# A change to a kernel

A Trainium2 kernel in Tile for eight cores. Each change is traced through the code before it is run; then its result is given, and at the end why.

## The inputs

From the reference program:

~~~python
D_MODEL = 1024
BATCH = 1
SEQ = 1024
DEPTH = 1
MEM_LEN = 256
CONV_CH = D_MODEL
CONV_K = 31
DIFF_HEADS = D_MODEL // 128
DIFF_HEAD_DIM = 64
DIFF_V_DIM = 2 * DIFF_HEAD_DIM
DIFF_WIDTH = DIFF_HEADS * DIFF_V_DIM
X_HEADS = 4
X_HEAD_DIM = D_MODEL // X_HEADS
X_WIDTH = X_HEADS * X_HEAD_DIM
N_BRANCH = 3
Q_BLOCK = 128
IN_SIZES = (
    2 * CONV_CH,
    CONV_CH,
    DIFF_WIDTH,
    DIFF_WIDTH,
    DIFF_WIDTH,
    DIFF_WIDTH,
    X_WIDTH,
    X_WIDTH,
    N_BRANCH * D_MODEL,
)
IN_COLS = sum(IN_SIZES)
IN_SPLITS = tuple(int(c) for c in np.cumsum(IN_SIZES)[:-1])
kernel_name = "hybrid_conformer_diffattn_memxattn_gated"
_drawn_inputs = setup_float32
def setup_float32(seed: int = 0) -> dict:
    key = jax.random.key(0)
    ks = jax.random.split(key, 24)
    f32 = jnp.float32
    L, D = DEPTH, D_MODEL
    def nrm(k, shape, scale):
        return jax.random.normal(k, shape, f32) * scale
    def gain(k, shape):
        return 1.0 + 0.05 * jax.random.normal(k, shape, f32)
    return {
        "x": jax.random.normal(ks[0], (BATCH, SEQ, D), f32),
        "mem": jax.random.normal(ks[1], (BATCH, MEM_LEN, D), f32),
        "norm_g": gain(ks[2], (L, D)),
        "mem_norm_g": gain(ks[3], (L, D)),
        "w_in": nrm(ks[4], (L, D, IN_COLS), D ** -0.5),
        "conv_dw": nrm(ks[5], (L, CONV_K, CONV_CH), CONV_K ** -0.5),
        "conv_dw_b": nrm(ks[6], (L, CONV_CH), 0.02),
        "conv_ln_g": gain(ks[7], (L, CONV_CH)),
        "conv_ln_b": nrm(ks[8], (L, CONV_CH), 0.02),
        "w_conv_proj": nrm(ks[9], (L, CONV_CH, D), CONV_CH ** -0.5),
        "diff_qn_g": gain(ks[10], (L, DIFF_HEAD_DIM)),
        "diff_kn_g": gain(ks[11], (L, DIFF_HEAD_DIM)),
        "lambda_q1": nrm(ks[12], (L, DIFF_HEAD_DIM), 0.1),
        "lambda_k1": nrm(ks[13], (L, DIFF_HEAD_DIM), 0.1),
        "lambda_q2": nrm(ks[14], (L, DIFF_HEAD_DIM), 0.1),
        "lambda_k2": nrm(ks[15], (L, DIFF_HEAD_DIM), 0.1),
        "diff_subln_g": gain(ks[16], (L, DIFF_V_DIM)),
        "w_diff_proj": nrm(ks[17], (L, DIFF_WIDTH, D), DIFF_WIDTH ** -0.5),
        "w_mem_kv": nrm(ks[18], (L, D, 2 * X_WIDTH), D ** -0.5),
        "x_qn_g": gain(ks[19], (L, X_HEAD_DIM)),
        "x_kn_g": gain(ks[20], (L, X_HEAD_DIM)),
        "w_x_proj": nrm(ks[21], (L, X_WIDTH, D), X_WIDTH ** -0.5),
        "w_out": nrm(ks[22], (L, D, D), D ** -0.5),
    }
def setup_float32(seed=0):
    import zlib
    import numpy as np
    out = dict(_drawn_inputs(seed))
    spreads = {}
    factors = {'mem_norm_g': 8.0,
     'conv_dw_b': 7.5,
     'conv_ln_g': 15.86,
     'conv_ln_b': 41.654,
     'diff_qn_g': 4.55,
     'diff_kn_g': 4.884,
     'lambda_q1': 3.276,
     'lambda_q2': 200.0,
     'diff_subln_g': 13.503,
     'x_qn_g': 8.0,
     'x_kn_g': 8.0}
    for name, (base, spread) in spreads.items():
        noise = np.random.default_rng([zlib.crc32(name.encode()), seed]).standard_normal(out[name].shape)
        drawn = base * np.exp(spread * noise) if base else spread * noise
        out[name] = __import__('jax').numpy.asarray(drawn.astype(out[name].dtype))
    for name, factor in factors.items():
        out[name] = (out[name] * factor).astype(out[name].dtype)
    return out
def setup_inputs():
    return {k: jnp.asarray(v).astype(jnp.bfloat16) for k, v in setup_float32(0).items()}
~~~

## The kernel

This version passes the check below.

~~~python
import numpy as np
import concourse.bass as bass
from concourse import mybir
BF = mybir.dt.bfloat16
F32 = mybir.dt.float32
H16 = mybir.dt.float16
AF = mybir.ActivationFunctionType
OP = mybir.AluOpType
AX = mybir.AxisListType
G8 = ("core_a", "core_b", "hbm")
GROUPS = [list(range(8))]
SET_N = "natural_log_exp_and_others"
SET_S = "silu_and_others"
def input_shard_spec():
    return {
        "conv_dw": (None, None, G8),
        "conv_dw_b": (None, G8),
    }
def kernel(tc, ins, outs):
    nc = tc.nc
    out = outs[0]
    ds = bass.ds
    slopes = nc.inline_tensor(
        np.repeat((2.0 ** -np.arange(1, 9)).astype(np.float32)[:, None], 128, 1), name="slopes"
    )
    with (
        tc.sbuf_pool(name="persist", bufs=1) as P,
        tc.sbuf_pool(name="work", bufs=2) as W,
        tc.psum_pool(name="psum", bufs=1) as PS,
        tc.manual_schedule(),
    ):
        def mm(dt=F32):
            return PS.tile([128, 512] if dt == F32 else [128, 1024], dt, name="mm", tag="mm", bufs=3)
        def big(dt=F32):
            return PS.tile([128, 1024] if dt == F32 else [128, 2048], dt, name="s", tag="s", bufs=2)
        pid = nc.sync.partition_id()
        hoff = (pid // 2) * 256
        c128 = pid * 128
        pe_half = nc.tensor.partition_id() % 2
        hT = P.tile([128, 2, 8, 8, 64], H16, name="hT", tag="hT")
        cin = P.tile([128, 8, 2, 128], BF, name="cin")
        xin = P.tile([128, 8, 2, 64], BF, name="xin")
        din = P.tile([128, 8, 128], BF, name="din")
        xo = P.tile([128, 1024], BF, name="xo")
        xrows = ins["x"][0].rearrange("(h t) f -> h t f", h=2)
        for h in range(2):
            nc.sync.dma_start(out=xo[64 * h:64 * h + 64], in_=xrows[h, ds(pid * 64, 64)])
        memn = P.tile([128, 2, 1024], BF, name="memn", tag="e4", bufs=2)
        nc.sync.dma_start(out=memn[:], in_=ins["mem"][0].rearrange("(b p) f -> p b f", p=128))
        win = ins["w_in"][0].rearrange("(k p) c -> p k c", p=128)
        wkv = ins["w_mem_kv"][0].rearrange("(k p) c -> p k c", p=128)
        def load_w(name, src, width=128):
            t = P.tile([128, 8, width], BF, name=name, tag=f"w{width}", bufs=7 if width == 128 else 3)
            nc.sync.dma_start(out=t[:], in_=src)
            return t
        wxk = load_w("wxk", wkv[:, :, ds(hoff, 256)], 256)
        wxv = load_w("wxv", wkv[:, :, ds(1024 + hoff, 256)], 256)
        wb = load_w("wb", win[:, :, ds(1024 + c128, 128)])
        slope = P.tile([128, 1], F32, name="slope")
        nc.sync.dma_start(out=slope[:], in_=slopes[ds(pid, 1), :].rearrange("a p -> p a"))
        ident = P.tile([128, 128], BF, name="ident")
        nc.gpsimd.memset(ident[:], 1.0)
        nc.gpsimd.affine_select(out=ident[:], in_=ident[:], compare_op=OP.is_equal, fill=0.0, base=0,
                                pattern=[[-1, 128]], channel_multiplier=1)
        idh = P.tile([128, 128], H16, name="idh")
        nc.gpsimd.tensor_copy(idh[:], ident[:])
        eps6 = P.tile([128, 1], F32, name="eps6")
        nc.gpsimd.memset(eps6[:], 1e-6)
        eps5 = P.tile([128, 1], F32, name="eps5")
        nc.gpsimd.memset(eps5[:], 1e-5)
        vec = P.tile([128, 72], F32, name="vec")
        cols = {}
        def col(key):
            return vec[:, cols[key][0]:cols[key][0] + cols[key][1]]
        def vrows(specs, base):
            n = sum(k for _, _, k, _ in specs)
            t = P.tile([n, 128], BF, name=f"vr{base}")
            r0 = 0
            for eng, key, k, srcs in specs:
                w = 128 // len(srcs)
                for j, src in enumerate(srcs):
                    eng.dma_start(out=t[r0:r0 + k, w * j:w * j + w], in_=src)
                cols[key] = (base + r0, k)
                r0 += k
            return t, n
        def vk(key):
            return [ins[key][0].rearrange("(k p) -> k p", p=128)]
        vrA, nA = vrows([(nc.scalar, "norm_g", 8, vk("norm_g")), (nc.scalar, "mem_norm_g", 8, vk("mem_norm_g")),
                         (nc.scalar, "x_kn_g", 2, vk("x_kn_g"))], 0)
        nc.scalar.preload_act_table_set(SET_N)
        vrB, nB = vrows([(nc.scalar, "conv_dw", 31, [ins["conv_dw"][0]]), (nc.scalar, "conv_dw_b", 1, vk("conv_dw_b")),
                         (nc.gpsimd, "conv_ln_g", 8, vk("conv_ln_g")), (nc.gpsimd, "conv_ln_b", 8, vk("conv_ln_b")),
                         (nc.gpsimd, "x_qn_g", 2, vk("x_qn_g")), (nc.gpsimd, "diff_subln_g", 1, vk("diff_subln_g")),
                         (nc.gpsimd, "diff_qn_g", 1, [ins["diff_qn_g"][:]] * 2),
                         (nc.gpsimd, "diff_kn_g", 1, [ins["diff_kn_g"][:]] * 2)], nA)
        o256 = P.tile([128, 128], BF, name="o256")
        nc.gpsimd.memset(o256[:], 1.0 / 256)
        ng, mg, xkg = col("norm_g"), col("mem_norm_g"), col("x_kn_g")
        def rstd(dst, src, scale, eps):
            nc.scalar.activation(dst, src, AF.Ln, bias=eps[:], scale=scale)
            nc.scalar.activation(dst, dst, AF.Exp, scale=-0.5)
        with tc.collective(
            replica_groups=GROUPS,
            shared_outs=[hT[:], cin[:], xin[:], din[:]],
            sems=6,
            stream="main",
        ) as cc:
            sems = list(cc.sems)
            def bcast(dst, src, cc=cc, sems=sems, **pat):
                s = sems.pop(0)
                inc = cc.remote_dma_broadcast_einops(dst, src, remote_sem=s, **pat)
                cc.wait_inc(s, inc, acquire=[dst])
            pv = mm(BF)
            nc.tensor.transpose(pv[:, 0:nA], vrA[:], ident[0:nA, 0:nA])
            nc.vector.tensor_copy(vec[:, 0:nA], pv[:, 0:nA])
            junk = P.tile([128, 1024], BF, name="junk", tag="vn")
            ss = P.tile([128, 1], F32, name="ss")
            xh = P.tile([128, 1024], H16, name="xh", tag="xh")
            hs = P.tile([128, 2, 8, 64], H16, name="hs")
            nc.vector.tensor_tensor_reduce(junk[:], xo[:], xo[:], 1.0, 0.0, OP.mult, OP.add, ss[:])
            rstd(ss[:], ss[:], 1.0 / 1024, eps6)
            nc.vector.tensor_scalar(xh[:], xo[:], ss[:], None, OP.mult)
            ph = mm(H16)
            for k in range(8):
                nc.tensor.transpose(ph[:, k * 128:(k + 1) * 128], xh[:, k * 128:(k + 1) * 128], idh[:])
            phv = ph[:].rearrange("p (k h t) -> p k h t", k=8, h=2)
            for h in range(2):
                nc.vector.tensor_tensor(hs[:, h], phv[:, :, h], ng.unsqueeze(2).broadcast_to([128, 8, 64]), OP.mult)
                bcast(hT[:, h], hs[:, h], repeat="R p k t -> S p R k t")
            hown = P.tile([128, 8, 2, 64], H16, name="hown")
            for h in range(2):
                nc.gpsimd.tensor_copy(hown[:, :, h], hs[:, h])
            hown = hown[:].rearrange("p k h t -> p k (h t)")
            wa = P.tile([128, 8, 128], BF, name="wa", tag="w128", bufs=7)
            nc.vector.memset(wa[:, 0, 0:1], 0.0)
            nc.sync.dma_start(out=wa[:], in_=win[:, :, ds(c128, 128)])
            wcg = load_w("wcg", win[:, :, ds(2048 + c128, 128)])
            wdg = load_w("wdg", win[:, :, ds(6144 + c128, 128)])
            wxg = load_w("wxg", win[:, :, ds(8192 + hoff, 256)], 256)
            wq = load_w("wq", win[:, :, ds(3072 + c128, 128)])
            wk = load_w("wk", win[:, :, ds(4096 + c128, 128)])
            wv = load_w("wv", win[:, :, ds(5120 + c128, 128)])
            wxq = load_w("wxq", win[:, :, ds(7168 + hoff, 256)], 256)
            def load_big(src, n):
                t = P.tile([128, 8, 512], BF, name="wbig", tag="wbig", bufs=6)
                nc.sync.dma_start(out=t[:], in_=src[:, :, n * 512:(n + 1) * 512])
                return t
            wm = [[load_big(win[:, :, 9216 + 1024 * i:10240 + 1024 * i], n) for n in range(2)] for i in range(3)]
            wp = {(key, n): load_big(ins[key][0].rearrange("(k p) c -> p k c", p=128), n)
                  for key in ("w_conv_proj", "w_x_proj", "w_diff_proj", "w_out") for n in range(2)}
            mh = P.tile([128, 2, 1024], H16, name="mh", tag="e4", bufs=2)
            mT = P.tile([128, 8, 256], H16, name="mT", tag="e4", bufs=2)
            mss = P.tile([128, 2], F32, name="mss")
            junk2 = P.tile([128, 1024], BF, name="junk2", tag="kT")
            for b in range(2):
                nc.scalar.activation(junk2[:], memn[:, b], AF.Square, accum_out=mss[:, b:b + 1])
            rstd(mss[:], mss[:], 1.0 / 1024, eps6)
            pm = big(H16)
            for b in range(2):
                nc.vector.tensor_scalar(mh[:, b], memn[:, b], mss[:, b:b + 1], None, OP.mult)
            for k in range(8):
                for b in range(2):
                    nc.tensor.transpose(pm[:, k * 256 + b * 128:k * 256 + (b + 1) * 128],
                                        mh[:, b, k * 128:(k + 1) * 128], idh[:])
            for k in range(8):
                src = pm[:, k * 256:(k + 1) * 256]
                if k % 2:
                    nc.vector.tensor_scalar(mT[:, k], src, mg[:, k:k + 1], None, OP.mult)
                else:
                    nc.scalar.activation(mT[:, k], src, AF.Copy, scale=mg[:, k:k + 1])
            def norm256(pss, n, gcol, dst):
                pn = mm()
                for d in range(2):
                    sq = W.tile([128, 512], BF, name="sq")
                    nc.scalar.activation(sq[:, :n], pss[d], AF.Square)
                    nc.tensor.matmul(pn[:, :n], lhsT=o256[:], rhs=sq[:, :n], start=d == 0, stop=d == 1)
                rr = W.tile([128, 512], F32, name="rr")
                rstd(rr[:, :n], pn[:, :n], 1.0, eps6)
                for d in range(2):
                    nc.vector.scalar_tensor_tensor(dst[:, d], pss[d], gcol[:, d:d + 1], rr[:, :n], OP.mult, OP.mult)
            xkT = P.tile([128, 2, 256], H16, name="xkT")
            xvn = P.tile([128, 2, 256], BF, name="xvn")
            pk = mm()
            for d in range(2):
                for k in range(8):
                    nc.tensor.matmul(pk[:, d * 256:(d + 1) * 256], lhsT=wxk[:, k, d * 128:(d + 1) * 128],
                                     rhs=mT[:, k], start=k == 0, stop=k == 7)
            pvv = mm()
            for b in range(2):
                for k in range(8):
                    nc.tensor.matmul(pvv[:, b * 256:(b + 1) * 256], lhsT=mT[:, k, b * 128:(b + 1) * 128],
                                     rhs=wxv[:, k], start=k == 0, stop=k == 7)
            norm256([pk[:, 0:256], pk[:, 256:512]], 256, xkg, xkT)
            nc.vector.tensor_copy(xvn[:].rearrange("p a b -> p (a b)"), pvv[:])
            pv2 = mm(BF)
            nc.tensor.transpose(pv2[:, 0:nB], vrB[:], ident[0:nB, 0:nB])
            nc.vector.tensor_copy(vec[:, nA:nA + nB], pv2[:, 0:nB])
            cb, lng, lnb, kg = col("conv_dw_b"), col("conv_ln_g"), col("conv_ln_b"), col("diff_kn_g")
            xqg = P.tile([128, 2], F32, name="xqg")
            sg, qg = P.tile([128, 1], F32, name="sg"), P.tile([128, 1], F32, name="qg")
            dwb = P.tile([128, 31], F32, name="dwb")
            nc.vector.tensor_scalar(dwb[:], col("conv_dw"), 0.5, None, OP.mult)
            nc.vector.tensor_scalar(qg[:], col("diff_qn_g"), -0.125, None, OP.mult)
            nc.vector.tensor_scalar(xqg[:], col("x_qn_g"), 1.0 / 16, None, OP.mult)
            nc.vector.tensor_scalar(sg[:], col("diff_subln_g"), 0.8, None, OP.mult)
            u = P.tile([128, 30 + 1024], BF, name="u")
            nc.gpsimd.memset(u[:, 0:30], 0.0)
            bo = P.tile([128, 128], BF, name="bo")
            nc.gpsimd.memset(bo[:], 0.0)
            nc.gpsimd.memset(bo[0:64, 0:64], 1.0 / 64)
            nc.gpsimd.memset(bo[64:128, 64:128], 1.0 / 64)
            o128 = P.tile([128, 128], BF, name="o128")
            nc.gpsimd.memset(o128[:], 1.0 / 128)
            o1k = P.tile([128, 128], BF, name="o1k")
            nc.gpsimd.memset(o1k[:], 1.0 / 1024)
            qz = P.tile([128, 2, 1024], H16, name="qz", tag="qz")
            nc.gpsimd.memset(qz[64:128, 0], 0.0)
            nc.gpsimd.memset(qz[0:64, 1], 0.0)
            lam4 = P.tile([128, 4, 64], BF, name="lam4")
            for i, nm in enumerate(("lambda_q1", "lambda_k1", "lambda_q2", "lambda_k2")):
                nc.gpsimd.dma_start(out=lam4[:, i], in_=ins[nm][0].partition_broadcast(128))
            diagw = P.tile([128, 31, 128], BF, name="diagw")
            for k in range(31):
                nc.gpsimd.tensor_scalar(diagw[:, k], ident[:], dwb[:, k:k + 1], 1.0, OP.mult, OP.mult)
            biasT = P.tile([128, 1024], F32, name="biasT")
            nc.gpsimd.iota(biasT[:], pattern=[[-1, 1024]], base=896, channel_multiplier=1,
                           allow_small_or_imprecise_dtypes=True)
            nc.gpsimd.tensor_scalar(biasT[:], biasT[:], slope[:], 0.0, OP.mult, OP.add)
            nc.gpsimd.affine_select(out=biasT[:], in_=biasT[:], compare_op=OP.is_ge, fill=1e30, base=896,
                                    pattern=[[-1, 1024]], channel_multiplier=1)
            def proj(w, h, ps):
                for k in range(8):
                    nc.tensor.matmul(ps, lhsT=w[:, k], rhs=hT[:, h, :, k, :], start=k == 0, stop=k == 7)
                return ps
            nc.scalar.preload_act_table_set(SET_S)
            cpk = P.tile([128, 8, 2, 128], BF, name="cpk")
            cpv = cpk[:].rearrange("p s c (h t) -> p s c h t", h=2)
            dgs = P.tile([128, 1024], BF, name="dgs")
            xgs = P.tile([128, 2, 512], BF, name="xgs")
            ths = []
            for h in range(2):
                ps = proj(wb, h, mm()[:])
                th = W.tile([128, 512], BF, name="th", tag="g", bufs=2)
                nc.scalar.activation(th[:], ps, AF.Tanh, scale=0.5)
                ths.append(th)
            for h in range(2):
                ps = proj(wa, h, mm()[:])
                nc.vector.scalar_tensor_tensor(u[:, 30 + h * 512:30 + (h + 1) * 512], ths[h][:], 1.0, ps, OP.add, OP.mult)
            for h in range(2):
                ps = proj(wcg, h, mm()[:])
                nc.scalar.activation(cpv[:, :, 1, h, :], ps.rearrange("p (s t) -> p s t", s=8), AF.Silu)
            for h in range(2):
                ps = proj(wdg, h, mm()[:])
                nc.scalar.activation(dgs[:, h * 512:(h + 1) * 512], ps, AF.Silu)
            def xproj(w, d, ps):
                for k in range(8):
                    nc.tensor.matmul(ps, lhsT=w[:, k, d * 128:(d + 1) * 128],
                                     rhs=hT[:, ds(pe_half, 1), :, k, :].rearrange("p a r t -> p (a r) t"),
                                     start=k == 0, stop=k == 7)
                return ps
            for d in range(2):
                ps = xproj(wxg, d, mm()[:])
                nc.scalar.activation(xgs[:, d], ps, AF.Silu)
            nc.scalar.preload_act_table_set(SET_N)
            lj = P.tile([128, 64], F32, name="lj")
            ld = P.tile([128, 2], F32, name="ld")
            for i in range(2):
                nc.vector.tensor_tensor_reduce(lj[:], lam4[:, 2 * i], lam4[:, 2 * i + 1], 1.0, 0.0, OP.mult, OP.add,
                                               ld[:, i:i + 1])
            nc.scalar.activation(ld[:], ld[:], AF.Exp)
            nlam = P.tile([128, 1], F32, name="nlam")
            nc.vector.tensor_tensor(nlam[:], ld[:, 1:2], ld[:, 0:1], OP.subtract)
            nc.vector.tensor_scalar(nlam[:], nlam[:], -0.2, None, OP.add)
            kT = P.tile([128, 1024], H16, name="kT", tag="kT")
            vn = P.tile([128, 8, 128], BF, name="vn", tag="vn")
            sqs = {}
            def qk_a(w, h, ps):
                proj(w, h, ps)
                sq = W.tile([128, 512], BF, name="sq")
                nc.scalar.activation(sq[:], ps, AF.Square)
                return sq
            def qk_b(isq, h, ps, sq):
                sl = slice(h * 512, (h + 1) * 512)
                pn = mm()
                nc.tensor.matmul(pn[:], lhsT=bo[:], rhs=sq[:], start=True, stop=True)
                rr = W.tile([128, 512], F32, name="rr")
                rstd(rr[:], pn[:], 1.0, eps6)
                if isq:
                    for m in range(2):
                        p = slice(64 * m, 64 * m + 64)
                        nc.vector.scalar_tensor_tensor(qz[p, m, sl], ps[p, :], qg[p, :], rr[p, :], OP.mult, OP.mult)
                else:
                    nc.vector.scalar_tensor_tensor(kT[:, sl], ps, kg, rr[:], OP.mult, OP.mult)
            def v_a(hv):
                ps = proj(wv, hv, mm()[:])
                vt = W.tile([128, 512], BF, name="sq")
                nc.scalar.activation(vt[:], ps, AF.Copy)
                return vt
            def v_b(hv, vt):
                pt = mm(BF)
                for b in range(4):
                    nc.tensor.transpose(pt[:, b * 128:(b + 1) * 128], vt[:, b * 128:(b + 1) * 128], ident[:])
                nc.vector.tensor_copy(vn[:, 4 * hv:4 * hv + 4].rearrange("p a b -> p (a b)"), pt[:, 0:512])
            pq, pk2 = big(), big()
            todo = [(wq, True, 0, pq[:, 0:512]), (wk, False, 0, pk2[:, 0:512]),
                    (wq, True, 1, pq[:, 512:]), (wk, False, 1, pk2[:, 512:])]
            prev = None
            for w, isq, h, ps in todo:
                sq = qk_a(w, h, ps)
                if prev:
                    qk_b(*prev)
                prev = (isq, h, ps, sq)
            vt0 = v_a(0)
            qk_b(*prev)
            vt1 = v_a(1)
            v_b(0, vt0)
            convp = {}
            def conv_part(h, k0, k1):
                if k0 == 0:
                    convp[h] = mm()
                ps = convp[h]
                for k in range(k0, k1):
                    nc.tensor.matmul(ps[:], lhsT=diagw[:, k], rhs=u[:, h * 512 + k:h * 512 + k + 512],
                                     start=k == 0, stop=k == 30)
                if k1 == 31:
                    nc.scalar.activation(cpv[:, :, 0, h, :], ps[:].rearrange("p (s t) -> p s t", s=8),
                                         AF.Identity, bias=cb)
                    if h == 1:
                        bcast(cin[:], cpk[:], rearrange="R p S c t -> S p R c t")
            xqT = P.tile([128, 2, 512], H16, name="xqT")
            xqp = {}
            def xq_part(d):
                xqp[d] = xproj(wxq, d, mm()[:])
                if d == 1:
                    norm256([xqp[0], xqp[1]], 512, xqg, xqT)
            xact = P.tile([128, 8, 2, 64], BF, name="xact")
            pT = P.tile([128, 2, 512], BF, name="pT", tag="pT")
            mst = {}
            def mem_S(b2):
                ps = mm()
                mx = W.tile([128, 2], F32, name="mx")
                l = W.tile([128, 2], F32, name="l")
                r = W.tile([128, 2], F32, name="r")
                pe = W.tile([128, 2, 256], BF, name="pe")
                pd = W.tile([128, 2, 128], BF, name="pd")
                for bb in range(2):
                    b = 2 * b2 + bb
                    for d in range(2):
                        nc.tensor.matmul(ps[:, bb * 256:(bb + 1) * 256], lhsT=xqT[:, d, b * 128:(b + 1) * 128],
                                         rhs=xkT[:, d], start=d == 0, stop=d == 1)
                nc.vector.tensor_reduce(mx[:], ps[:].rearrange("p (a b) -> p a b", a=2), AX.X, OP.max, negate=True)
                for bb in range(2):
                    nc.scalar.activation(pe[:, bb], ps[:, bb * 256:(bb + 1) * 256], AF.Exp,
                                         bias=mx[:, bb:bb + 1], accum_out=l[:, bb:bb + 1])
                nc.vector.reciprocal(r[:], l[:])
                for bb in range(2):
                    nc.vector.tensor_scalar(pd[:, bb], ident[:], r[:, bb:bb + 1], None, OP.mult)
                mst[b2] = (pe, pd)
            def mem_P(b2):
                pe, pd = mst[b2]
                pt = mm()
                for bb in range(2):
                    for kb in range(2):
                        nc.tensor.matmul(pt[:, kb * 256 + bb * 128:kb * 256 + (bb + 1) * 128],
                                         lhsT=pe[:, bb, kb * 128:(kb + 1) * 128], rhs=pd[:, bb],
                                         start=True, stop=True)
                nc.scalar.activation(pT[:, :, b2 * 256:(b2 + 1) * 256],
                                     pt[:].rearrange("p (a b) -> p a b", a=2), AF.Copy)
            def mem_V():
                for d in range(2):
                    ps = mm()
                    for kb in range(2):
                        nc.tensor.matmul(ps[:], lhsT=xvn[:, kb, d * 128:(d + 1) * 128], rhs=pT[:, kb],
                                         start=kb == 0, stop=kb == 1)
                    nc.vector.tensor_tensor(xact[:, :, d, :], ps[:].rearrange("p (s t) -> p s t", s=8),
                                            xgs[:, d].rearrange("p (s t) -> p s t", s=8), OP.mult)
                bcast(xin[:], xact[:], rearrange="R p S d t -> S p R d t")
            mraw = P.tile([128, 3, 1024], BF, name="mraw")
            def merge(i, n, on_act):
                ps = mm()
                for k in range(8):
                    nc.tensor.matmul(ps[:], lhsT=hown[:, k], rhs=wm[i][n][:, k], start=k == 0, stop=k == 7)
                dst = mraw[:, i, n * 512:(n + 1) * 512]
                if on_act:
                    nc.scalar.activation(dst, ps[:], AF.Copy)
                else:
                    nc.vector.tensor_copy(dst, ps[:])
            c1 = P.tile([128, 8, 128], F32, name="c1", tag="e4", bufs=2)
            cq = P.tile([128, 8, 128], BF, name="cq", tag="xh")
            lst = P.tile([128, 3, 128], F32, name="lst")
            def ln_a():
                nc.scalar.activation(cq[:], cin[:, :, 0], AF.Square)
            def ln_b():
                ps = mm()
                for r in range(8):
                    nc.tensor.matmul(ps[:, 0:128], lhsT=o1k[:], rhs=cin[:, r, 0], start=r == 0, stop=r == 7)
                for r in range(8):
                    nc.tensor.matmul(ps[:, 128:256], lhsT=o1k[:], rhs=cq[:, r], start=r == 0, stop=r == 7)
                nc.vector.tensor_copy(lst[:, 0], ps[:, 0:128])
                nc.vector.tensor_tensor(lst[:, 1], lst[:, 0], lst[:, 0], OP.mult)
                nc.vector.tensor_tensor(lst[:, 1], ps[:, 128:256], lst[:, 1], OP.subtract)
                nc.vector.tensor_scalar(lst[:, 1], lst[:, 1], 0.0, None, OP.max)
                rstd(lst[:, 1], lst[:, 1], 1.0, eps5)
                g = nc.gpsimd
                g.tensor_tensor(c1[:], cin[:, :, 0], lst[:, 0:1].broadcast_to([128, 8, 128]), OP.subtract)
                g.tensor_tensor(c1[:], c1[:], lst[:, 1:2].broadcast_to([128, 8, 128]), OP.mult)
                g.tensor_tensor(c1[:], c1[:], lng.unsqueeze(2).broadcast_to([128, 8, 128]), OP.mult)
                g.tensor_tensor(c1[:], c1[:], lnb.unsqueeze(2).broadcast_to([128, 8, 128]), OP.add)
            oT = P.tile([128, 1024], BF, name="oT")
            dact = P.tile([128, 8, 2, 64], BF, name="dact")
            ops_ = [None]
            st = {}
            def att_A(i):
                nk = 128 * (i + 1)
                mn = W.tile([128, 2], F32, name="mn")
                l = W.tile([128, 2], F32, name="al")
                pm = []
                for m in range(2):
                    ps = big()
                    for c in range(0, nk, 512):
                        n = min(512, nk - c)
                        nc.tensor.matmul(ps[:, c:c + n], lhsT=qz[:, m, i * 128:(i + 1) * 128], rhs=kT[:, c:c + n],
                                         start=True, stop=True)
                    sb = W.tile([128, 1024], F32, name="sb", tag="sb")
                    nc.vector.tensor_tensor_reduce(sb[:, :nk], ps[:, :nk], biasT[:, 1024 - nk:], 1.0, 3e38,
                                                   OP.add, OP.min, mn[:, m:m + 1])
                    pb = W.tile([128, 1024], BF, name=f"pb{m}")
                    nc.scalar.activation(pb[:, :nk], sb[:, :nk], AF.Exp, scale=-1.0, bias=mn[:, m:m + 1],
                                         accum_out=l[:, m:m + 1])
                    pm.append(pb)
                st[i] = [pm, l]
            def att_B(i):
                nk = 128 * (i + 1)
                pm, l = st[i]
                r = W.tile([128, 2], F32, name="ar")
                nc.vector.reciprocal(r[:], l[:])
                nc.vector.tensor_tensor(r[:, 1:2], r[:, 1:2], nlam[:], OP.mult)
                a = W.tile([128, 1024], BF, name="t2")
                nc.vector.tensor_scalar(a[:, :nk], pm[1][:, :nk], r[:, 1:2], None, OP.mult)
                nc.vector.scalar_tensor_tensor(a[:, :nk], pm[0][:, :nk], r[:, 0:1], a[:, :nk], OP.mult, OP.add)
                st[i].append(a)
            def att_C(i):
                a = st[i][2]
                pt = mm(BF)
                for j in range(i + 1):
                    nc.tensor.transpose(pt[:, j * 128:(j + 1) * 128], a[:, j * 128:(j + 1) * 128], ident[:])
                aT = W.tile([128, 8, 128], BF, name="aT")
                nc.scalar.activation(aT[:, :i + 1], pt[:, :128 * (i + 1)].rearrange("p (j q) -> p j q", q=128), AF.Copy)
                st[i].append(aT)
            def att_D(i):
                aT = st[i][3]
                if i % 4 == 0:
                    ops_[0] = PS.tile([128, 512], F32, name="po", tag="po", bufs=1)
                po = ops_[0]
                for j in range(i + 1):
                    nc.tensor.matmul(po[:, (i % 4) * 128:(i % 4 + 1) * 128], lhsT=vn[:, j], rhs=aT[:, j],
                                     start=j == 0, stop=j == i)
            def att_N(h):
                sl = slice(h * 512, (h + 1) * 512)
                po = ops_[0]
                sq = W.tile([128, 512], BF, name="sq")
                nc.scalar.activation(sq[:], po[:], AF.Square)
                pn = mm()
                nc.tensor.matmul(pn[:], lhsT=o128[:], rhs=sq[:], start=True, stop=True)
                rr = W.tile([128, 512], F32, name="rr")
                rstd(rr[:], pn[:], 1.0, eps6)
                nc.vector.scalar_tensor_tensor(oT[:, sl], po[:], sg[:], rr[:], OP.mult, OP.mult)
                nc.vector.tensor_tensor(dact[:, :, h, :], oT[:, sl].rearrange("p (s t) -> p s t", s=8),
                                        dgs[:, sl].rearrange("p (s t) -> p s t", s=8), OP.mult)
                if h == 1:
                    bcast(din[:], dact[:].rearrange("p s h t -> p s (h t)"), rearrange="R p S t -> S p R t")
            fill = {
                (0, 0): [lambda: v_b(1, vt1), lambda: conv_part(0, 0, 8)], (0, 1): [lambda: conv_part(0, 8, 16)],
                (1, 0): [lambda: conv_part(0, 16, 24)], (1, 1): [lambda: conv_part(0, 24, 31)],
                (2, 0): [lambda: conv_part(1, 0, 8)], (2, 1): [lambda: conv_part(1, 8, 16)],
                (3, 0): [lambda: conv_part(1, 16, 24)], (3, 1): [lambda: conv_part(1, 24, 31)],
                (4, 0): [lambda: xq_part(0)], (4, 1): [lambda: xq_part(1)],
                (5, 0): [lambda: mem_S(0), lambda: merge(0, 0, True), lambda: mem_S(1)],
                (5, 1): [lambda: mem_P(0), ln_a, lambda: mem_P(1)],
                (6, 0): [lambda: merge(0, 1, True), mem_V],
                (6, 1): [lambda: merge(1, 0, False), ln_b],
                (7, 0): [lambda: merge(1, 1, True)],
                (7, 1): [lambda: merge(2, 0, False)],
                (8, 0): [lambda: merge(2, 1, True)],
                (8, 1): [],
            }
            for i in range(9):
                if i < 8:
                    att_A(i)
                if i > 0:
                    att_B(i - 1)
                for f in fill[i, 0]:
                    f()
                if i > 0:
                    att_C(i - 1)
                for f in fill[i, 1]:
                    f()
                if i > 0:
                    att_D(i - 1)
                if i in (4, 8):
                    att_N(i // 4 - 1)
            nc.scalar.preload_act_table_set(SET_S)
            cact = P.tile([128, 8, 128], BF, name="cact")
            nc.scalar.activation(c1[:], c1[:], AF.Silu)
            nc.vector.tensor_tensor(cact[:], c1[:], cin[:, :, 1], OP.mult)
            for i in range(3):
                nc.scalar.activation(mraw[:, i], mraw[:, i], AF.Tanh, scale=0.5)
            xiv = P.tile([128, 4, 2, 2, 64], BF, name="xiv", tag="pT")
            for h in range(2):
                nc.gpsimd.tensor_copy(xiv[:, :, :, h], xin[:].rearrange("p (j h) d t -> p j h d t", h=2)[:, :, h])
            xiv = xiv[:].rearrange("p j d h t -> p (j d) (h t)")
            acts = {
                "w_conv_proj": [cact[:, r] for r in range(8)],
                "w_x_proj": [xiv[:, k] for k in range(8)],
                "w_diff_proj": [din[:, r] for r in range(8)],
            }
            ya = P.tile([128, 2, 512], F32, name="ya", tag="e4", bufs=2)
            yt = W.tile([128, 2, 512], F32, name="yt", tag="sb")
            yb = P.tile([128, 1024], BF, name="yb", tag="kT")
            for key, mi in (("w_conv_proj", 0), ("w_x_proj", 2), ("w_diff_proj", 1)):
                for n in range(2):
                    sl = slice(n * 512, (n + 1) * 512)
                    ps = mm()
                    for k in range(8):
                        nc.tensor.matmul(ps[:], lhsT=acts[key][k], rhs=wp[key, n][:, k], start=k == 0, stop=k == 7)
                    first = key == "w_conv_proj"
                    dst = ya[:, n] if first else yt[:, n]
                    nc.vector.scalar_tensor_tensor(dst, mraw[:, mi, sl], 1.0, ps[:], OP.add, OP.mult)
                    if key == "w_x_proj":
                        nc.vector.tensor_tensor(ya[:, n], ya[:, n], yt[:, n], OP.add)
                    elif key == "w_diff_proj":
                        nc.vector.tensor_tensor(yb[:, sl], ya[:, n], yt[:, n], OP.add)
        yT = P.tile([128, 8, 128], BF, name="yT", tag="qz")
        for n in range(2):
            pt = mm(BF)
            for j in range(4):
                k = 4 * n + j
                nc.tensor.transpose(pt[:, j * 128:(j + 1) * 128], yb[:, k * 128:(k + 1) * 128], ident[:])
            nc.scalar.activation(yT[:, 4 * n:4 * n + 4], pt[:, 0:512].rearrange("p (j q) -> p j q", q=128), AF.Copy)
        oact = P.tile([128, 2, 512], BF, name="oact", tag="vn")
        oall = P.tile([128, 2, 8, 512], BF, name="oall", tag="hT")
        outv = out[0].rearrange("(h r t) f -> h t r f", h=2, r=8)
        with tc.collective(replica_groups=GROUPS, shared_outs=[oall[:]], sems=2, stream="outs") as cc2:
            sems2 = list(cc2.sems)
            for n in range(2):
                ps = mm()
                for k in range(8):
                    nc.tensor.matmul(ps[:], lhsT=yT[:, k], rhs=wp["w_out", n][:, k], start=k == 0, stop=k == 7)
                nc.vector.scalar_tensor_tensor(oact[:, n], ps[:], 0.5, xo[:, n * 512:(n + 1) * 512], OP.mult, OP.add)
                bcast(oall[:, n], oact[:, n], cc2, sems2, repeat="R p f -> S p R f")
                for h in range(2):
                    nc.sync.dma_start(out=outv[h, :, :, n * 512:(n + 1) * 512], in_=oall[64 * h:64 * h + 64, n])
~~~

## The check

Each version is built for the chip and then run in the instruction-level simulator with its race detector on. The run must end, and the outputs must be finite and agree with the reference within bounds. A version can fail by a data race, a semaphore race, a deadlock, NaN or inf, wrong values, a read of memory that it has not written, or a refusal by the build. The simulator fills memory that was never written with NaN and refuses most reads of bytes that still belong to an earlier tile. Tile gives a tile its slot at its first write; tiles of one tag take their slots in the order in which the code first writes them, while other ready work may be reordered; a deadlock over slots is found when the kernel is built.

## Change 1, to the kernel above

~~~diff
--- before.py
+++ after.py
@@ -147,7 +147,7 @@
                 return t
             wm = [[load_big(win[:, :, 9216 + 1024 * i:10240 + 1024 * i], n) for n in range(2)] for i in range(3)]
             wp = {(key, n): load_big(ins[key][0].rearrange("(k p) c -> p k c", p=128), n)
-                  for key in ("w_conv_proj", "w_x_proj", "w_diff_proj", "w_out") for n in range(2)}
+                  for key in ("w_x_proj", "w_conv_proj", "w_diff_proj", "w_out") for n in range(2)}
             mh = P.tile([128, 2, 1024], H16, name="mh", tag="e4", bufs=2)
             mT = P.tile([128, 8, 256], H16, name="mT", tag="e4", bufs=2)
             mss = P.tile([128, 2], F32, name="mss")
@@ -180,18 +180,21 @@
                     nc.vector.scalar_tensor_tensor(dst[:, d], pss[d], gcol[:, d:d + 1], rr[:, :n], OP.mult, OP.mult)
             xkT = P.tile([128, 2, 256], H16, name="xkT")
             xvn = P.tile([128, 2, 256], BF, name="xvn")
-            pk = mm()
-            for d in range(2):
-                for k in range(8):
-                    nc.tensor.matmul(pk[:, d * 256:(d + 1) * 256], lhsT=wxk[:, k, d * 128:(d + 1) * 128],
-                                     rhs=mT[:, k], start=k == 0, stop=k == 7)
-            pvv = mm()
-            for b in range(2):
-                for k in range(8):
-                    nc.tensor.matmul(pvv[:, b * 256:(b + 1) * 256], lhsT=mT[:, k, b * 128:(b + 1) * 128],
-                                     rhs=wxv[:, k], start=k == 0, stop=k == 7)
-            norm256([pk[:, 0:256], pk[:, 256:512]], 256, xkg, xkT)
-            nc.vector.tensor_copy(xvn[:].rearrange("p a b -> p (a b)"), pvv[:])
+            xkr = W.tile([128, 512], F32, name="xkr", tag="sb")
+            def mem_k():
+                pk = mm()
+                for d in range(2):
+                    for k in range(8):
+                        nc.tensor.matmul(pk[:, d * 256:(d + 1) * 256], lhsT=wxk[:, k, d * 128:(d + 1) * 128],
+                                         rhs=mT[:, k], start=k == 0, stop=k == 7)
+                nc.vector.tensor_copy(xkr[:], pk[:])
+            def mem_v():
+                pvv = mm()
+                for b in range(2):
+                    for k in range(8):
+                        nc.tensor.matmul(pvv[:, b * 256:(b + 1) * 256], lhsT=mT[:, k, b * 128:(b + 1) * 128],
+                                         rhs=wxv[:, k], start=k == 0, stop=k == 7)
+                nc.vector.tensor_copy(xvn[:].rearrange("p a b -> p (a b)"), pvv[:])
             pv2 = mm(BF)
             nc.tensor.transpose(pv2[:, 0:nB], vrB[:], ident[0:nB, 0:nB])
             nc.vector.tensor_copy(vec[:, nA:nA + nB], pv2[:, 0:nB])
@@ -243,6 +246,7 @@
                 th = W.tile([128, 512], BF, name="th", tag="g", bufs=2)
                 nc.scalar.activation(th[:], ps, AF.Tanh, scale=0.5)
                 ths.append(th)
+                (mem_k, mem_v)[h]()
             for h in range(2):
                 ps = proj(wa, h, mm()[:])
                 nc.vector.scalar_tensor_tensor(u[:, 30 + h * 512:30 + (h + 1) * 512], ths[h][:], 1.0, ps, OP.add, OP.mult)
@@ -281,7 +285,7 @@
                 return sq
             def qk_b(isq, h, ps, sq):
                 sl = slice(h * 512, (h + 1) * 512)
-                pn = mm()
+                pn = PS.tile([128, 512], F32, name="po", tag="po", bufs=1)
                 nc.tensor.matmul(pn[:], lhsT=bo[:], rhs=sq[:], start=True, stop=True)
                 rr = W.tile([128, 512], F32, name="rr")
                 rstd(rr[:], pn[:], 1.0, eps6)
@@ -301,11 +305,11 @@
                 for b in range(4):
                     nc.tensor.transpose(pt[:, b * 128:(b + 1) * 128], vt[:, b * 128:(b + 1) * 128], ident[:])
                 nc.vector.tensor_copy(vn[:, 4 * hv:4 * hv + 4].rearrange("p a b -> p (a b)"), pt[:, 0:512])
-            pq, pk2 = big(), big()
-            todo = [(wq, True, 0, pq[:, 0:512]), (wk, False, 0, pk2[:, 0:512]),
-                    (wq, True, 1, pq[:, 512:]), (wk, False, 1, pk2[:, 512:])]
+            todo = [(wq, True, 0, lambda: big()[:, 0:512]), (wk, False, 0, lambda: big()[:, 0:512]),
+                    (wq, True, 1, lambda: mm()[:]), (wk, False, 1, lambda: mm()[:])]
             prev = None
-            for w, isq, h, ps in todo:
+            for w, isq, h, alloc in todo:
+                ps = alloc()
                 sq = qk_a(w, h, ps)
                 if prev:
                     qk_b(*prev)
@@ -313,6 +317,7 @@
             vt0 = v_a(0)
             qk_b(*prev)
             vt1 = v_a(1)
+            norm256([xkr[:, 0:256], xkr[:, 256:512]], 256, xkg, xkT)
             v_b(0, vt0)
             convp = {}
             def conv_part(h, k0, k1):
@@ -410,17 +415,24 @@
             dact = P.tile([128, 8, 2, 64], BF, name="dact")
             ops_ = [None]
             st = {}
-            def att_A(i):
+            def att_S(i):
                 nk = 128 * (i + 1)
-                mn = W.tile([128, 2], F32, name="mn")
-                l = W.tile([128, 2], F32, name="al")
-                pm = []
+                pss = []
                 for m in range(2):
                     ps = big()
                     for c in range(0, nk, 512):
                         n = min(512, nk - c)
                         nc.tensor.matmul(ps[:, c:c + n], lhsT=qz[:, m, i * 128:(i + 1) * 128], rhs=kT[:, c:c + n],
                                          start=True, stop=True)
+                    pss.append(ps)
+                st[i] = [pss]
+            def att_X(i):
+                nk = 128 * (i + 1)
+                mn = W.tile([128, 2], F32, name="mn")
+                l = W.tile([128, 2], F32, name="al")
+                pm = []
+                for m in range(2):
+                    ps = st[i][0][m]
                     sb = W.tile([128, 1024], F32, name="sb", tag="sb")
                     nc.vector.tensor_tensor_reduce(sb[:, :nk], ps[:, :nk], biasT[:, 1024 - nk:], 1.0, 3e38,
                                                    OP.add, OP.min, mn[:, m:m + 1])
@@ -469,26 +481,39 @@
                                         dgs[:, sl].rearrange("p (s t) -> p s t", s=8), OP.mult)
                 if h == 1:
                     bcast(din[:], dact[:].rearrange("p s h t -> p s (h t)"), rearrange="R p S t -> S p R t")
+            cact = P.tile([128, 8, 128], BF, name="cact")
+            xiv = P.tile([128, 8, 128], BF, name="xiv", tag="pT")
+            acts = {"w_conv_proj": cact, "w_x_proj": xiv, "w_diff_proj": din}
+            pps = {}
+            def x_gather():
+                for h in range(2):
+                    nc.gpsimd.tensor_copy(
+                        xiv[:].rearrange("p (j d) (h t) -> p j d h t", d=2, h=2)[:, :, :, h],
+                        xin[:].rearrange("p (j h) d t -> p j h d t", h=2)[:, :, h])
+            def pproj(key, n):
+                ps = big()[:, 0:512] if key == "w_x_proj" else mm()[:]
+                for k in range(8):
+                    nc.tensor.matmul(ps, lhsT=acts[key][:, k], rhs=wp[key, n][:, k], start=k == 0, stop=k == 7)
+                pps[key, n] = ps
+            L = lambda f, *a: (lambda: f(*a))
             fill = {
-                (0, 0): [lambda: v_b(1, vt1), lambda: conv_part(0, 0, 8)], (0, 1): [lambda: conv_part(0, 8, 16)],
-                (1, 0): [lambda: conv_part(0, 16, 24)], (1, 1): [lambda: conv_part(0, 24, 31)],
-                (2, 0): [lambda: conv_part(1, 0, 8)], (2, 1): [lambda: conv_part(1, 8, 16)],
-                (3, 0): [lambda: conv_part(1, 16, 24)], (3, 1): [lambda: conv_part(1, 24, 31)],
-                (4, 0): [lambda: xq_part(0)], (4, 1): [lambda: xq_part(1)],
-                (5, 0): [lambda: mem_S(0), lambda: merge(0, 0, True), lambda: mem_S(1)],
-                (5, 1): [lambda: mem_P(0), ln_a, lambda: mem_P(1)],
-                (6, 0): [lambda: merge(0, 1, True), mem_V],
-                (6, 1): [lambda: merge(1, 0, False), ln_b],
-                (7, 0): [lambda: merge(1, 1, True)],
-                (7, 1): [lambda: merge(2, 0, False)],
-                (8, 0): [lambda: merge(2, 1, True)],
-                (8, 1): [],
+                (0, 0): [L(v_b, 1, vt1), L(xq_part, 0), L(xq_part, 1)], (0, 1): [],
+                (1, 0): [L(merge, 0, 0, True)], (1, 1): [L(merge, 0, 1, False)],
+                (2, 0): [L(conv_part, 0, 0, 8), L(mem_S, 0)], (2, 1): [L(conv_part, 0, 8, 16), L(mem_S, 1)],
+                (3, 0): [L(conv_part, 0, 16, 24), L(mem_P, 0)], (3, 1): [L(conv_part, 0, 24, 31), L(mem_P, 1)],
+                (4, 0): [L(conv_part, 1, 0, 8), mem_V], (4, 1): [L(conv_part, 1, 8, 16)],
+                (5, 0): [L(conv_part, 1, 16, 24)], (5, 1): [L(conv_part, 1, 24, 31)],
+                (6, 0): [L(merge, 1, 0, True)], (6, 1): [L(merge, 1, 1, False), ln_a],
+                (7, 0): [L(merge, 2, 0, True), ln_b], (7, 1): [L(merge, 2, 1, False)],
+                (8, 0): [x_gather, L(pproj, "w_x_proj", 0)], (8, 1): [L(pproj, "w_x_proj", 1)],
             }
             for i in range(9):
                 if i < 8:
-                    att_A(i)
+                    att_S(i)
                 if i > 0:
                     att_B(i - 1)
+                if i < 8:
+                    att_X(i)
                 for f in fill[i, 0]:
                     f()
                 if i > 0:
@@ -500,36 +525,27 @@
                 if i in (4, 8):
                     att_N(i // 4 - 1)
             nc.scalar.preload_act_table_set(SET_S)
-            cact = P.tile([128, 8, 128], BF, name="cact")
             nc.scalar.activation(c1[:], c1[:], AF.Silu)
             nc.vector.tensor_tensor(cact[:], c1[:], cin[:, :, 1], OP.mult)
-            for i in range(3):
+            for i in (2, 0, 1):
                 nc.scalar.activation(mraw[:, i], mraw[:, i], AF.Tanh, scale=0.5)
-            xiv = P.tile([128, 4, 2, 2, 64], BF, name="xiv", tag="pT")
-            for h in range(2):
-                nc.gpsimd.tensor_copy(xiv[:, :, :, h], xin[:].rearrange("p (j h) d t -> p j h d t", h=2)[:, :, h])
-            xiv = xiv[:].rearrange("p j d h t -> p (j d) (h t)")
-            acts = {
-                "w_conv_proj": [cact[:, r] for r in range(8)],
-                "w_x_proj": [xiv[:, k] for k in range(8)],
-                "w_diff_proj": [din[:, r] for r in range(8)],
-            }
             ya = P.tile([128, 2, 512], F32, name="ya", tag="e4", bufs=2)
             yt = W.tile([128, 2, 512], F32, name="yt", tag="sb")
             yb = P.tile([128, 1024], BF, name="yb", tag="kT")
-            for key, mi in (("w_conv_proj", 0), ("w_x_proj", 2), ("w_diff_proj", 1)):
+            def combine(key, mi, n):
+                sl = slice(n * 512, (n + 1) * 512)
+                first = key == "w_x_proj"
+                dst = ya[:, n] if first else yt[:, n]
+                nc.vector.scalar_tensor_tensor(dst, mraw[:, mi, sl], 1.0, pps[key, n], OP.add, OP.mult)
+                if key == "w_conv_proj":
+                    nc.vector.tensor_tensor(ya[:, n], ya[:, n], yt[:, n], OP.add)
+                elif key == "w_diff_proj":
+                    nc.vector.tensor_tensor(yb[:, sl], ya[:, n], yt[:, n], OP.add)
+            for key, mi in (("w_x_proj", 2), ("w_conv_proj", 0), ("w_diff_proj", 1)):
                 for n in range(2):
-                    sl = slice(n * 512, (n + 1) * 512)
-                    ps = mm()
-                    for k in range(8):
-                        nc.tensor.matmul(ps[:], lhsT=acts[key][k], rhs=wp[key, n][:, k], start=k == 0, stop=k == 7)
-                    first = key == "w_conv_proj"
-                    dst = ya[:, n] if first else yt[:, n]
-                    nc.vector.scalar_tensor_tensor(dst, mraw[:, mi, sl], 1.0, ps[:], OP.add, OP.mult)
-                    if key == "w_x_proj":
-                        nc.vector.tensor_tensor(ya[:, n], ya[:, n], yt[:, n], OP.add)
-                    elif key == "w_diff_proj":
-                        nc.vector.tensor_tensor(yb[:, sl], ya[:, n], yt[:, n], OP.add)
+                    if key != "w_x_proj":
+                        pproj(key, n)
+                    combine(key, mi, n)
         yT = P.tile([128, 8, 128], BF, name="yT", tag="qz")
         for n in range(2):
             pt = mm(BF)
~~~

### Trace

1. Inventory, in diff order.
 - `wp` dict: the load order on tag `wbig` (6 slots) becomes x, conv, diff, out.
 - `mem_k`/`mem_v`: the memory K and V projections become functions. K is parked in `xkr` (work pool, tag `sb`, F32 [128,512]).
 - They are called after each `wb` projection.
 - `qk_b`: `pn` moves from tag `mm` (3 banks) to `po` (1 bank).
 - `todo`: two q/k outputs stay in tag `s`, two move to `mm`.
 - `norm256(... xkT)` now sits between `vt1 = v_a(1)` and `v_b(0, vt0)`.
 - `att_A` is split into `att_S`/`att_X`.
 - `x_gather`, `pproj` and a new `fill` table are added. `cact`, `xiv` are declared earlier, `xiv` as [128,8,128].
 - `combine` reorders the tail.

2. `wbig`. The six `wm` tiles fill six slots; the x weights take the next two after `merge(0,0)` and `merge(0,1)` at trip 1. The conv pair follows trip 6, the diff pair trip 7, and `w_out` the x projections at trip 8. Every release precedes the matmul that needs the new tile, so this order is consistent.

3. `w256` has 3 slots for `wxk, wxv, wxg, wxq`. The `wxq` load needs `wxk` read out, now in `mem_k`. On the PE that lies after `proj(wb, 0)`, which needs `wb` and `hT[:, 0]`. The `wb` load and the `hT` broadcast are written before the `wxq` load, so no loop arises from them.

4. `xkr`. Written by `nc.vector.tensor_copy(xkr[:], pk[:])`, all 512 columns, before `norm256` reads columns 0:256 and 256:512. PSUM to SBUF on VectorE is legal. The `sb` slot is 4096 bytes and `xkr` needs 2048. `e4`: `mT` stays live through `mem_v`; `c1` follows `mh`, and `ya` comes much later.

5. `po` for `qk_b`. Four successive `pn` tiles, each finished by `rstd`'s first `Ln` read before the next one's matmul; `att_D(0)` then takes the bank. PSUM remains 3 + 4 + 1 = 8 banks.

6. `mm` in the q/k section. wq,1 takes one slot, wk,1 a second, `v_a(0)` a third. `v_a(1)` takes the slot of wq,1 freed by `qk_b` of wq,1, which is written before `v_a(0)`. The next `mm` tile is the `pn` of `norm256`, for which the slot of `v_a(0)` or wk,1 is free. The banks therefore suffice here.

7. The other pool used by `norm256` is `W`, with `bufs=2`: `sq = W.tile([128, 512], BF, name="sq")`. Who else uses that name? `qk_a`: `sq = W.tile(... name="sq")`. `v_a`: `vt = W.tile([128, 512], BF, name="sq")`; and, only after trips 4 and 8, `att_N`: `sq = W.tile([128, 512], BF, name="sq")`. No tag is given, so the tile's name is taken as its tag. That reading fits the code: `f"pb{m}"`, `"al"` beside `"l"` and `"ar"` beside `"r"` separate tiles by name while the Python variables coincide. So `vt0`, `vt1` and the squares share two slots.

8. Running the `sq` ring by hand, slots a and b.
 - wq,0 square: a. wk,0 square: b. `qk_b(wq,0)` reads a: a free.
 - wq,1 square: a. `qk_b(wk,0)`: b free.
 - wk,1 square: b. `qk_b(wq,1)`: a free.
 - `vt0 = v_a(0)`: a. `qk_b(*prev)` for wk,1: b free.
 - `vt1 = v_a(1)`: b.
 Now both slots are held. `vt0` is read only by `v_b(0, vt0)`, and `vt1` only by `L(v_b, 1, vt1)` in `fill[0, 0]`.

9. Next in the code: `norm256([xkr[:, 0:256], xkr[:, 256:512]], 256, xkg, xkT)`. Its first act for d=0 is `nc.scalar.activation(sq[:, :n], pss[d], AF.Square)`, a first write of a third `sq` tile while a and b are both live. Does anything free a slot before it? The preceding `qk_b(*prev)` gave up b, but `vt1` took it. The release of a needs the four transposes in `v_b(0, vt0)`, written after `norm256`.

10. Could those transposes run ahead? The kernel is under `tc.manual_schedule()`, and on the PE `norm256`'s `nc.tensor.matmul(pn[:, :n], lhsT=o256[:], rhs=sq[:, :n] ...)` stands before them. The Trainium skill's TensorE page says matmuls start and complete in program order, with only weight loads pulled ahead; a transpose is a matmul there. So that matmul waits for `sq`, and the transposes wait behind it.

11. Would a reordering scheduler escape? `v_b` allocates `pt = mm(BF)`, and `norm256` allocates `pn = mm()` earlier in the code. Tiles of tag `mm` are first written in code order, so `pt` cannot be written before `pn`, whose first write needs the square. The cycle is: Square waits for slot a; slot a waits for the transposes of `vt0`; the transposes wait for `pn`'s first write; that waits for the Square. `v_b(1, vt1)` is later still, so slot b offers no exit.

12. Was the old text free of it? There `norm256` for `xkT` stood before any `v_a`, and `v_b(0, vt0)` followed `vt1` directly. The next `sq` came in `xq_part(1)`, after both `v_b` calls. The cycle is thus created by the new position of the call.

13. Remaining places. `convp[0]` holds one `mm` slot over trips 2 and 3, with `mem_S`, `att_C` and `mem_P` as short-lived others: at most three live. `xq_part` in (0,0): two held plus one `pn`, three slots. `att_S(i)` waits for `att_X(i-1)` reads, written earlier. The two `s` slots hold the x projections from trip 8 until `combine`, with no further `big()`.

14. `pT` is read in `mem_V` at trip 4; `xiv` takes its slot at trip 8. `xiv` index `(j d)` with `(h t)` matches the former layout. `combine` adds x, then conv, then diff, each with its own `mi`; the sum is the same.

15. Weighing. The only fault found is the `sq` cycle of steps 8 to 11. It depends on no timing: three live tiles in two slots, with the release written behind the demand on both ACT's input and the PE. The uncertain link is that an unnamed tag defaults to the `name` argument, which the naming pattern supports. Forecast: the build should find a slot deadlock on `sq` before any simulation.

Verdict before the run: it deadlocks (chance of passing: 6 in 100).

### Result

The version deadlocked.

~~~text
concourse.bass_interp.DeadlockException: Deadlock detected!
Tile wbig_215 (needed by I-216, InstDMACopy from kernel.py::146) is waiting for a slot of tag 'wbig' (without tag= or offset=, a tile's tag is its name) of pool 'persist' (bufs=6); all of that tag's slots are held by wbig_203, wbig_205, wbig_207, wbig_209, wbig_211, wbig_213.
Tile sq_582 (needed by I-583, InstActivation from kernel.py::175) is waiting for a slot of tag 'sq' (without tag= or offset=, a tile's tag is its name) of pool 'work' (bufs=2); all of that tag's slots are held by sq_562, sq_579.
If the tiles on a line above must be live at the same time, raise bufs= for their tag or give some of them another tag.
Core 0, ins I-218, InstDMACopy from kernel.py::146 deadlocked waiting for instruction I-216, InstDMACopy from kernel.py::146 to start in instruction I-218
Core 0, ins I-220, InstDMACopy from kernel.py::146 deadlocked waiting for instruction I-218, InstDMACopy from kernel.py::146 to start in instruction I-220
Core 0, ins I-584, InstMatmult from kernel.py::176 deadlocked waiting for instruction I-583, InstActivation from kernel.py::175 to complete in instruction I-584
Core 0, ins I-586, InstActivation from kernel.py::175 deadlocked waiting for instruction I-583, InstActivation from kernel.py::175 to start in instruction I-586
Core 0, ins I-587, InstMatmult from kernel.py::176 deadlocked waiting for instruction I-586, InstActivation from concourse/ker
~~~

## Trying a fix

Steps 8 to 11 found this fault: sq_582, wanted by I-583, is the first square of norm256, and its holders sq_562 and sq_579 are vt0 and vt1. The wbig_215 wait is a consequence. The call needs vt0's transposes written before it; exchanging two lines supplies that without another buffer.

~~~diff
--- before.py
+++ after.py
@@ -318,6 +318,6 @@
             qk_b(*prev)
             vt1 = v_a(1)
+            v_b(0, vt0)
             norm256([xkr[:, 0:256], xkr[:, 256:512]], 256, xkg, xkT)
-            v_b(0, vt0)
             convp = {}
             def conv_part(h, k0, k1):
~~~

The transposes of vt0 free one sq slot; the two squares of norm256 pass through it in turn, each freed by its own matmul, while vt1 keeps the other. The three mm banks suffice, and xkT is ready before mem_S at trip 2. No space is added. A hidden risk is a fault in the rearranged fill, since nothing after the deadlock was checked; the counts of mm, s, sb and wbig show none. Chance of passing: 88 in 100.

The patched version passed the check.

The run confirms that exchanging the two calls removes the deadlock, and that the rest of the change passes the check with it; the patched version was not run on a chip. The patch cures the fault and undoes nothing of the change. It gives up only the place of `norm256` ahead of the transposes of `vt0`. By the same count, the call could also stand before `vt1 = v_a(1)`, which no run tested.

## Why change 1 failed

The rule is that a new tile of a tag with `bufs=2` can be written only after one of two live tiles has had its last use (here a read), and that use may not itself wait for the new tile. The message states that without `tag=` or `offset=` a tile's tag is its name.

On a chip. The build stops while the instructions are being ordered, so no program exists and nothing reaches a chip.

The trace in hindsight. Step 8 decided it: the hand-run ring ends with `vt0` in a and `vt1` in b, and steps 9 to 11 place the third request ahead of the releases.

The doubt left in step 15, that an unnamed tag defaults to the `name` argument, rested in step 7 on naming habits; the message confirms it in words. Step 2's release order for `wbig` stands: that line of the message is the same block seen further on. The patched version keeps the other placements reviewed in steps 4, 5, 6, 13 and 14, apart from the point at which the moved `norm256` reads `xkr` and takes its `pn`. The check found no second fault behind this one.

To carry over. When a call that allocates from a rotating tag is moved, list every tile sharing that tag, including those that share it only through `name=`, and count how many are live at the new place. If all slots are taken, check that the last use of one of those tiles does not itself wait for the new tile, whether through the order of an engine's instructions or through another tag; a release written before the new request is the simple way to ensure it.
